# A change to a kernel

A Trainium2 kernel in raw Bass. Each change is traced through the code before it is run; then its result is given, and at the end why.

## The inputs

From the reference program:

~~~python
D_MODEL = 1024
BATCH = 1
SEQ = 256
DEPTH = 2
GRID_W = 64
CTX_LEN = 256
HEAD_DIM = 64
MIX_WIDTH = D_MODEL
N_MIX_HEADS = MIX_WIDTH // HEAD_DIM
N_DIR = 2
RET_HEADS = N_MIX_HEADS // 4
RET_WIDTH = RET_HEADS * HEAD_DIM
RET_CHUNK = 128
GDN_HEADS = N_MIX_HEADS // 4
GDN_WIDTH = GDN_HEADS * HEAD_DIM
GDN_CHUNK = 64
GDN_CONV = 5
SWA_HEADS = N_MIX_HEADS - RET_HEADS - GDN_HEADS
SWA_KV_HEADS = SWA_HEADS // 4
SWA_GROUP = SWA_HEADS // SWA_KV_HEADS
SWA_WIDTH = SWA_HEADS * HEAD_DIM
SWA_KV_WIDTH = SWA_KV_HEADS * HEAD_DIM
WINDOW = 128
ATTN_BLOCK = 128
ROPE_BASE = 10000.0
RET_COLS = 4 * RET_WIDTH
GDN_COLS = 4 * GDN_WIDTH + 2 * N_DIR * GDN_HEADS
SWA_COLS = SWA_WIDTH + 2 * SWA_KV_WIDTH
IN_COLS = RET_COLS + GDN_COLS + SWA_COLS
DENSE_FF = 2816
N_EXPERTS = 8
TOP_K = 2
EXPERT_FF = 3584
MOE_BLOCK = 128
N_DENSE_LAYERS = (DEPTH + 1) // 2
N_MOE_LAYERS = DEPTH // 2
EPS = 1e-6
kernel_name = 'hybrid_retention_deltanet_swa_moe_dit'
~~~

The reference program's inputs, by name, type and shape:

~~~text
x: float32 [1, 256, 1024]
c: float32 [1, 1024]
ctx: float32 [1, 256, 1024]
c_ctx: float32 [1024]
ada_w: float32 [2, 1024, 6144]
ada_b: float32 [2, 6144]
norm1_g: float32 [2, 1024]
w_in: float32 [2, 1024, 2832]
ret_decay: float32 [2, 2, 4]
ret_gn_g: float32 [2, 256]
gdn_conv_w: float32 [2, 5, 768]
gdn_a_log: float32 [2, 2, 4]
gdn_dt_bias: float32 [2, 2, 4]
gdn_norm_g: float32 [2, 64]
swa_sink: float32 [2, 8]
w_out: float32 [2, 1024, 1024]
norm2_g: float32 [2, 1024]
ffn_w1: float32 [1, 1024, 2816]
ffn_w3: float32 [1, 1024, 2816]
ffn_w2: float32 [1, 2816, 1024]
router_w: float32 [1, 1024, 8]
moe_w1: float32 [1, 8, 1024, 3584]
moe_w3: float32 [1, 8, 1024, 3584]
moe_w2: float32 [1, 8, 3584, 1024]
final_g: float32 [1024]
~~~

## The kernel

This version passes the check below. Parts that the changes do not touch are left out, as marked.

~~~python
from contextlib import ExitStack
import numpy as np
import concourse.bass as bass
from concourse import mybir
F32 = mybir.dt.float32
I32 = mybir.dt.int32
ALU = mybir.AluOpType
ACT = mybir.ActivationFunctionType
AX_X = mybir.AxisListType.X
P = 128
D = 1024
DT = D // P
CTX = 256
LAT = 256
TOK = CTX + LAT
TT = TOK // P
HD = 64
SCALE = HD ** -0.5
# ... lines 19 to 40 left out
UNITS = 8
# ... lines 42 to 110 left out
        self.sems, self.count, self.at = {}, {}, {}
# ... lines 112 to 115 left out
    def mark(self, name, key, n=1):
        self.count[name] = self.count.get(name, 0) + n
        assert (name, key) not in self.at, (name, key)
        self.at[name, key] = self.count[name]
        return self.sem(name), n
    def when(self, name, key):
        if self.known is None:
            return self.sem(name), 1
        return self.sem(name), self.known.at[name, key]
    def note(self, name, key, value):
        assert (name, key) not in self.at, (name, key)
        self.at[name, key] = value
    def noted(self, name, key, default):
        return self.at.get((name, key), default) if self.known is None else self.known.at[name, key]
def build(nc, A, out, ctab, known):
    ctx = ExitStack()
    with ctx:
        L = Ledger(nc, ctx, known)
        mark, when = L.mark, L.when
        def sb(name, n, dt=F32):
            return ctx.enter_context(nc.sbuf_tensor(name, [P, n], dt))
        ring = sb("ring", NSLOT * SLOT)
# ... lines 138 to 150 left out
        rows = sb("rows", 64)
# ... lines 152 to 154 left out
        def const(name, i=None):
            o, n = CONST[name]
            return table[:, o:o + n] if i is None else table[:, o + i * CHUNK:o + (i + 1) * CHUNK]
# ... lines 158 to 168 left out
        carve.at = SLOT
        rqk, rv, sq, skd, sv, decay, smask, sc, pr, pt, krot, taps = carve(
            arena, (2048, 1024, 2048, 1024, 512, 2048, 3072, 1024, 1024, 1024, 512, 1024))
        oraw2, osq2, odev2 = ([x[:, i * 512:(i + 1) * 512] for i in range(2)] for x in (sc, pr, pt))
        rqk = rqk.rearrange("p (c n) -> p c n", c=4)
        rv = rv.rearrange("p (t n) -> p t n", t=TT)
        sq = sq.rearrange("p (c n) -> p c n", c=4)
        skd = skd.rearrange("p (c n) -> p c n", c=2)
        sv = sv.rearrange("p (t n) -> p t n", t=TT)
        assert carve.at <= 5 * SLOT
        carve.at = 0
# ... lines 180 to 186 left out
        def prob(i, nk):
            at = i % UNITS * 512
            return arena[:, at:at + nk]
# ... lines 190 to 217 left out
        def window_pairs(l):
            return [(m, t) for m in range(4) for t in range(0 if l == 0 else 2, TT)]
        def pair_cols(j):
            return slice(2 * j % UNITS, 2 * j % UNITS + 2)
# ... lines 222 to 226 left out
        def growth(h):
            return grp(sc, h % 2)
        LATE = [("z", 1, 0), ("z", 1, 1), ("rg", 1, 0), ("rg", 1, 1)] + [("rv", 1, t) for t in range(TT)]
# ... lines 230 to 247 left out
        def blocks(f):
            v = slot(where["up", f]).rearrange("p (h k w m n) -> p h k w m n", h=2, k=4, w=2, m=2)
# ... lines 250 to 254 left out
        def down_block(half, p):
            n = FF_PARTS[half][1] - FF_PARTS[half][0]
            v = slot(where["down", half, p])[:, 0:n * 2 * P].rearrange("p (k j i n) -> p k j i n", j=2, i=2, n=P)
# ... lines 258 to 271 left out
        IN_PAIRS = [("gqk", 0), ("gqk", 1), ("gvz", 0), ("gvz", 1), ("sq", 0), ("sq", 1), ("rqk", 0), ("rqk", 1), ("rvg", 1)]
# ... lines 273 to 275 left out
        def in_blocks(i):
            name, q = IN_PAIRS[i]
            w = kslot(where[name, 0])
# ... lines 279 to 286 left out
        def in_dst(i, m, n):
            name, q = IN_PAIRS[i]
# ... lines 289 to 291 left out
            to = zgate if name == "gvz" else rgate if name == "rvg" else sq if name == "sq" else rqk
# ... lines 293 to 334 left out
        mx, nmx, rsm, es, den = (sml(UNITS) for _ in range(5))
        lgt, lsum, l256, ln1, ealog = sml(8), sml(4), sml(8), sml(4), sml(8)
        sink8 = sml(8)
# ... lines 338 to 362 left out
        def step_decay(n):
# ... lines 364 to 366 left out
            return x[:, :, 0:2].unsqueeze(3).broadcast_to([P, 2, 2, HD])
# ... lines 368 to 371 left out
        where = {}
        def load(key, s, pieces):
            loads.append((key, s, pieces))
            where[key] = s
        def wtile(ap, c0, n):
            return ap[:, c0:c0 + n].rearrange("(k p) n -> p k n", p=P)
        def kslot(s, n=512):
            return slot(s)[:, 0:DT * n].rearrange("p (k n) -> p k n", k=DT)
        def first_ada(s):
            return slot(s).rearrange("p (k n) -> p k n", k=4)
        def load_ada(l, n, s):
            load(("ada", l, n), s, [(kslot(s), wtile(A["ada_w"][l], n * 512, 512))])
        for l in range(2):
            if l == 0:
                for i in range(4):
                    m, h = divmod(i, 2)
                    load(("ada_first", m, h), 3 + i,
                         [(first_ada(3 + i), wtile(A["ada_w"][0], m * 1024, 1024)[:, 4 * h:4 * h + 4, :])])
            W = A["w_in"][l]
            for n, (name, c0) in enumerate((("gqk", 1024), ("gvz", 1536), ("kvab", None), ("sq", 2064),
                                            ("rqk", 0), ("rvg", 512))):
                at = (2, 1, 0, 2, 0, 0)[n] if l else n % 3
                v = kslot(at)
                if name == "kvab":
                    pieces = [(v[:, :, 0:256], wtile(W, 2576, 256)), (v[:, :, 256:272], wtile(W, 2048, 16))]
                else:
                    pieces = [(v, wtile(W, c0, 512))]
                load((name, l), at, pieces)
            if l == 0:
                for i, (la, n) in enumerate([(0, n) for n in range(4, 12)] + [(1, n) for n in range(12)]):
                    load_ada(la, n, i % 2)
            for n in range(2):
                load(("wo", l, n), n, [(kslot(n), wtile(A["w_out"][l], n * 512, 512))])
            if l == 0:
                s = 3
                for half, (f0, f1) in enumerate(FF_PARTS):
                    for f in range(f0, f1, 2):
                        v = kslot(s)
# ... lines 410 to 489 left out
        def filled(key):
            return mark(f"bank_full{L.at['bank', key]}", key)
        def bank(key):
            return psum[L.noted("bank", key, 0)]
        def full(key):
            return when(f"bank_full{L.noted('bank', key, 0)}", key)
# ... lines 496 to 498 left out
            return L.sem(f"bank_read{L.noted('bank', key, 0)}"), 1
        def drained(key):
            return L.sem(f"bank_read{L.noted('bank', key, 0)}"), L.noted("turn", key, 1)
        def weights(key):
            return when(f"slot_full{where[key]}", key)
# ... lines 504 to 508 left out
            def step(ins):
                n[0] += 1
                ins.then_inc(sem, 1)
            def settle():
                eng.wait_ge(sem, n[0])
            return step, settle
        @block.sync
        def _(sp):
# ... lines 517 to 521 left out
            for key, s, pieces in loads:
                if key == ("sq", 0):
# ... lines 524 to 591 left out
        def _(pe):
            rot = [0]
            ada_bank = [None]
            def product(key, banks=range(8)):
                banks = [b for b in banks if b != ada_bank[0]]
                rot[0] += 1
                return open_bank(pe, key, banks[rot[0] % len(banks)])
            def mm(o, w, x, start=True, stop=True):
                return nc.tensor.matmul(o, w, x, start=start, stop=stop)
# ... lines 601 to 607 left out
            def ada_first():
# ... lines 609 to 615 left out
                for c in range(4):
                    ins = mm(psum[5][32 * c:32 * c + 32, :], condv[:, 4 * half + c, 6 - 2 * j:38 - 2 * j],
                             first_ada(where[piece])[:, c, i % 2 * 512:(i % 2 + 1) * 512], i == 0, i == 7)
# ... lines 619 to 624 left out
            def ada(count):
                for _ in range(count):
# ... lines 627 to 638 left out
                    for c in range(4):
                        k = 4 * half + c
                        ins = mm(psum[5][32 * c:32 * c + 32, :], condv[:, k, 6 - 2 * j:38 - 2 * j],
                                 kslot(where["ada", l, n])[:, k, :], (j, half) == (0, 0), (j, half) == (3, 1))
# ... lines 643 to 686 left out
                    ins = mm(o[:, t * P:(t + 1) * P], rstd[:, t:t + 1].to_broadcast([P, P]), ident)
                ins.then_inc(*filled(("rstd", n)))
            def by_channel(key, w, c, x, lo=0, ks=range(DT), banks=range(8)):
                o = product(key, banks)
# ... lines 691 to 698 stand in the diff
            late_at = [0]
            def late_half():
                i, half = divmod(late_at[0], 2)
                late_at[0] += 1
# ... lines 703 to 707 left out
                o, w = psum[L.at["bank", key]], kslot(where[source])
                for k in range(4 * half, 4 * half + 4):
                    if name == "rv":
# ... lines 711 to 756 left out
                fill_frees(("gqk", 0), ("q3", 1))
            def project_first():
                first_in_pairs()
                turn_vectors(1)
# ... lines 761 to 767 stand in the diff
                        for t in range(TT):
                            by_token(("vab", 0, t), w, P, 144, t)
                        fill_frees(("kvab", 0), ("vab", 0, TT - 1))
                    if q == 0 or name == "rvg":
# ... lines 772 to 779 stand in the diff
            def project(l):
                if l == 0:
                    project_first()
                    return
                project_by_half()
                for name in ("kvab", "sq", "rqk"):
                    pe.wait_ge(*weights((name, l)))
                    w = kslot(where[name, l])
                    if name == "kvab":
                        keys = [(("sk", l), 0)]
                    else:
                        keys = [((name, l, c), c) for c in range(4)]
                    for key, c in keys:
                        keys_values = name == "kvab" or name == "rqk" and c >= 2
                        by_channel(key, w, c, hT, 0 if keys_values else CTX)
                    if name == "kvab":
                        for t in range(TT):
# ... lines 797 to 818 stand in the diff
                        o = product(("pt", l, j, p), banks)
                        for k in range(2 if pairs[j][1] < 2 else 4):
                            ins = turn(o[:, k * P:(k + 1) * P], prob(2 * j + p, 512)[:, k * P:(k + 1) * P])
                        ins.then_inc(*filled(("pt", l, j, p)))
                def values(j):
                    m, t = pairs[j]
                    key = so_key(l, m)
                    if t == pairs[0][1] and not (l and m % 2):
# ... lines 827 to 829 left out
                    nk = 2 if t < 2 else 4
                    for p in range(2):
                        pe.wait_ge(*drained(("pt", l, j, p)))
                    for k in range(nk):
                        for p in range(2):
                            ins = mm(o[p * HD:p * HD + HD, at:at + P],
                                     sv[:, k, (m // 2) * HD:(m // 2) * HD + HD],
                                     pT(j, p)[:, k * P:(k + 1) * P], k == 0, k == nk - 1)
# ... lines 838 to 845 stand in the diff
                        ada(1)
                    if (l, j) == (0, 12):
                        ada_turn(0, 1)
                    if 0 <= j - LAG < len(pairs):
                        turn_probs(j - LAG)
                    if l and j < len(LATE):
                        late_half()
                    if len(pairs) <= j < len(pairs) + (2 if l else 3):
                        retention_scores(l, 0, j - len(pairs))
                    if 0 <= j - LAG - 1 < len(pairs):
                        values(j - LAG - 1)
                    if j == len(pairs):
# ... lines 858 to 868 left out
            def retention_scores(l, i, part):
                if (i, part) == (0, 0):
                    for c in range(4):
                        pe.wait_ge(*when("rqk_ready", (l, c)))
                    for t in range(TT):
                        pe.wait_ge(*drained(("rv", l, t)))
                o = [product(("rs", l, 2 * i + p, part), range(6)) for p in range(2)]
                qs = slice(0, CTX) if part == 2 else slice(CTX, TOK)
                for j in range(2):
                    kt = j if part != 1 else 2 + j
                    for p in range(2):
                        hp = slice(p * HD, p * HD + HD)
                        ins = mm(o[p][:, j * 256:(j + 1) * 256], rqk[hp, 2 + i, kt * P:(kt + 1) * P], rqk[hp, i, qs])
                        if j:
                            ins.then_inc(*filled(("rs", l, 2 * i + p, part)))
            def retention(l):
                parts, lo = (2 if l else 3), needed(l)
                def values(i):
# ... lines 887 to 891 left out
                    for j in range(2 if l == 0 else 0):
                        for p in range(2):
                            h = 2 * i + p
                            mm(o[p * HD:p * HD + HD, 0:CTX], rv[:, j, h * HD:h * HD + HD],
                               smk(h, 2)[:, j * 256:(j + 1) * 256], j == 0, j == 1)
                    for j in range(4):
                        for p in range(2):
                            h = 2 * i + p
                            ins = mm(o[p * HD:p * HD + HD, CTX:TOK], rv[:, j, h * HD:h * HD + HD],
# ... lines 901 to 921 left out
            def head_scale(which, l, squared, banks):
                tiles = range(needed(l) // P, TT)
                o = product((which + "var", l), banks)
# ... lines 925 to 933 left out
                for i in range(2):
                    o = product((which + "scale", l, i), banks)
                    for t in tiles:
                        for q in range(2):
                            ins = mm(o[q * HD:(q + 1) * HD, t * P:(t + 1) * P],
                                     hroot[:, t, i, q:q + 1].to_broadcast([P, HD]), ident)
# ... lines 940 to 963 left out
            def between(l, n, part):
# ... lines 965 to 978 left out
                w = kslot(where["wo", l, n // 4])
# ... lines 980 to 984 left out
            CHUNKS = (slice(0, CHUNK), slice(CHUNK, P))
            def delta(l):
# ... lines 987 to 1005 left out
                for t in range(TT):
# ... lines 1007 to 1013 left out
                    for a in range(parts):
                        for i in range(2):
                            for c in range(2):
                                ts = slice(t * P + c * CHUNK, t * P + (c + 1) * CHUNK)
                                for p in range(2):
                                    hp = slice(p * HD, p * HD + HD)
                                    if a:
                                        ins = mm(o[p][CHUNKS[c], 256 + i * CHUNK:256 + (i + 1) * CHUNK],
                                                 qkT[hp, 2 + i, ts], qkT[hp, i, ts])
                                    else:
                                        ins = mm(o[p][CHUNKS[c], 0:256].rearrange("p (d i n) -> p d i n", d=2, i=2)[:, :, i, :],
                                                 qkT[hp, 2 + i, ts], gBetas(t, i, c)[hp])
# ... lines 1026 to 1050 left out
                for d in range(2):
                    w = [product(("w", l, d, c), R6) for c in range(2)]
                    for t in range(TT):
                        pe.wait_ge(*when("inverse", (l, t)))
                        pe.wait_ge(*when("rhs", (l, d, t)))
                        for i in range(2):
                            for c, cs in enumerate(CHUNKS):
                                for p in range(2):
                                    h = 2 * i + p
                                    at = t * P + i * CHUNK
                                    ins = mm(w[c][p * HD:p * HD + HD, at:at + CHUNK],
                                             grp(gRW[d], t, 256)[cs, h * HD:h * HD + HD], head(gTT(d, t), h)[cs, :])
                                    if (t, i, p) == (TT - 1, 1, 1):
                                        ins.then_inc(*filled(("w", l, d, c)))
                for j in range(4):
                    u = product(("u", l, j), R6)
                    for h in range(4):
                        hs = slice(h * HD, h * HD + HD)
                        for half in range(2):
                            for d in range(2):
                                t, c = steps(d)[2 * j + half]
                                cs = CHUNKS[c]
                                at = half * 256 + h * HD
                                ins = mm(u[cs, at:at + HD], head(gTT(d, t), h)[cs, :], grp(gRU[d], t, 256)[cs, hs])
# ... lines 1075 to 1078 left out
                for n in range(8):
# ... lines 1080 to 1088 left out
                    for i in range(2):
                        for d, (t, c) in enumerate(at_step):
                            at = t * P + i * CHUNK
                            for p in range(2):
                                hp = slice(p * HD, p * HD + HD)
                                ins = mm(o[p][CHUNKS[c], i * HD:(i + 1) * HD], grp(gW[d], c)[hp, at:at + CHUNK],
                                         states[hp, d, i, :])
# ... lines 1096 to 1098 left out
                    for d, (t, c) in enumerate(at_step):
# ... lines 1100 to 1105 left out
                        for i in range(2):
                            at = i * P + c * CHUNK
                            for p in range(2):
                                hp = slice(p * HD, p * HD + HD)
                                ins = mm(psum[6 + d][hp, at:at + CHUNK], states[hp, d, i, :],
                                         grp(gQ[d], t, 256)[hp, at:at + CHUNK], i == 0, False)
# ... lines 1112 to 1119 left out
                    for i in range(2):
                        for d, (t, c) in enumerate(at_step):
                            cs = CHUNKS[c]
                            for p in range(2):
                                hs = slice((2 * i + p) * HD, (2 * i + p + 1) * HD)
                                ins = mm(o[d][p * HD:p * HD + HD, i * HD:(i + 1) * HD], grp(gKD[d], t, 256)[cs, hs],
# ... lines 1126 to 1130 left out
                    for i in range(2):
                        for d, (t, c) in enumerate(at_step):
# ... lines 1133 to 1136 left out
                            for p in range(2):
                                h = 2 * i + p
                                ins = mm(psum[6 + d][p * HD:p * HD + HD, at:at + CHUNK],
# ... lines 1140 to 1342 left out
                return L.sem(f"bank_full{L.at['bank', key]}"), L.at[f"bank_full{L.at['bank', key]}", key]
# ... lines 1344 to 1440 left out
            def item(u, deferred):
# ... lines 1442 to 1449 left out
                def up(kind, c):
                    bank0 = 0 if kind == "w1" else 2
                    n = width(c)
                    for b in parts(c):
                        nk = DT // len(parts(c))
# ... lines 1455 to 1577 left out
        def _(act):
# ... lines 1579 to 1586 left out
            def vectors(l):
# ... lines 1588 to 1596 left out
                for p in range(2):
                    act.dma_start(vrows[V_GDNG:V_GDNG + 1, l * P + p * HD:l * P + (p + 1) * HD],
# ... lines 1599 to 1609 left out
            def late_rows():
                vectors(1)
                for l in range(2):
                    for i, src in enumerate((A["ret_decay"][l].rearrange("d h -> (d h)"),
                                             A["gdn_a_log"][l].rearrange("d h -> (d h)"),
                                             A["gdn_dt_bias"][l].rearrange("d h -> (d h)"), A["swa_sink"][l])):
                        act.dma_start(rows[:, 32 * l + 8 * i:32 * l + 8 * i + 8], src.partition_broadcast(P))\
# ... lines 1617 to 1656 left out
            def norm_by_half():
                ctx_cols, lat_cols = slice(0, CTX), slice(CTX, TOK)
# ... lines 1659 to 1668 left out
                for k in range(4):
                    square(k, slice(0, TOK), drained(("wo", 0, k)), "square", (1, k))
# ... lines 1671 to 1695 left out
            def norm_after_ffn():
                ctx_cols, lat_cols = slice(0, CTX), slice(CTX, TOK)
# ... lines 1698 to 1729 left out
            def project(l):
# ... lines 1731 to 1739 left out
                if l == 0:
                    first_products(2, len(IN_PAIRS))
# ... lines 1742 to 1754 left out
                step(fn(lgt, rows[:, r:r + 8], ACT.Exp))
                step(fn(ealog, rows[:, r + 8:r + 16], ACT.Exp))
# ... lines 1757 to 1772 left out
            def window(l):
                pairs = window_pairs(l)
                def turned(j):
                    nk = CTX if pairs[j][1] < 2 else TOK
                    for p in range(2):
                        key = ("pt", l, j, p)
                        act.wait_ge(*full(key))
                        fn(pT(j, p)[:, 0:nk], bank(key)[:, 0:nk], ACT.Copy).then_inc(*read(key))
# ... lines 1781 to 1787 left out
                            .then_inc(*read(key))
                    else:
                        fn(oT[:, 4 + m, :], bank(key)[:, :], ACT.Copy).then_inc(*read(key))
                for j in range(len(pairs) + LAG + 2):
                    done = j - LAG - 2
                    if l and done >= 0 and pairs[done][1] == TT - 1:
                        out_tile(pairs[done][0])
                    if (l, j) == (0, 8):
                        ada_rows(0, 1)
                    if j < len(pairs):
                        m, t = pairs[j]
                        nk = CTX if t < 2 else TOK
                        act.wait_ge(*when("scored", (l, j)))
                        for p in range(2):
                            i = 2 * j + p
                            one_col = slice(i % UNITS, i % UNITS + 1)
                            if i >= UNITS:
                                act.wait_ge(*full(("pt", l, j - UNITS // 2, p)))
                            fn(prob(i, nk), bank(("sc", l, j, p))[:, 0:nk], ACT.Exp, scale=SCALE, bias=nmx[:, one_col],
                               accum_out=rsm[:, one_col]).then_inc(*read(("sc", l, j, p)))
                        cols = pair_cols(j)
                        fn(es[:, cols], es[:, cols], ACT.Exp).then_inc(*mark("exped", (l, j)))
# ... lines 1810 to 1814 left out
                    if (l, j) == (0, len(pairs) + 2):
                        ada_rows(0, 2)
                    if 0 <= j - LAG < len(pairs):
                        turned(j - LAG)
                    if l == 0 and done >= 0 and pairs[done][1] == TT - 1:
                        out_tile(pairs[done][0])
# ... lines 1821 to 1862 left out
            def delta(l):
# ... lines 1864 to 1878 left out
                def right_sides(t, d):
                    for h in range(4):
                        at, hs = 16 * d + 4 * t + h, slice(h * HD, h * HD + HD)
                        step(fn(grp(gRW[d], t, 256)[:, hs], tok[:, t, 256 + h * HD:256 + h * HD + HD], ACT.Copy,
                                scale=bgf[:, at:at + 1]))
                        ins = fn(grp(gRU[d], t, 256)[:, hs], tok[:, t, 512 + h * HD:512 + h * HD + HD], ACT.Copy,
# ... lines 1885 to 2044 left out
        def _(dve):
            v = nc.vector
            step, settle = stepper(dve, "dve_step")
            def halves(lo):
                return ([(slice(0, CTX), 1)] if lo == 0 else []) + [(slice(CTX, TOK), 0)]
# ... lines 2050 to 2057 left out
            def ada(l, g):
# ... lines 2059 to 2061 left out
                ms = slice(16 * g, 16 * g + 16)
# ... lines 2063 to 2079 left out
            def router_parts():
# ... lines 2081 to 2090 left out
                v.reduce_sum(shift_row, shift_prod.rearrange("p (k e) -> p e k", k=DT), AX_X)\
# ... lines 2092 to 2124 left out
            def in_weight_sums(i, js=(1, 2, 3, 4)):
                name, _ = IN_PAIRS[i]
                (a11, a12), (a21, a22) = in_blocks(i)
                terms = {1: (a21, a22, ALU.add), 2: (in_w(i, 1), a11, ALU.subtract), 3: (a11, a21, ALU.subtract),
                         4: (a12, in_w(i, 2), ALU.subtract)}
# ... lines 2130 to 2142 left out
            def in_x_sums(js):
                terms = {1: (xblock(0, 1), xblock(0, 0)), 2: (xblock(1, 1), in_x(1)),
                         3: (xblock(1, 1), xblock(0, 1)), 4: (xblock(1, 0), in_x(2))}
                for j in js:
# ... lines 2147 to 2155 left out
                    v.tensor_tensor(in_x(j), a, b, ALU.subtract).then_inc(*mark("xcomb", ("in", j)))
# ... lines 2157 to 2173 left out
            def rope_in_place(dst, name, mkey):
                x = dst[:, CTX:TOK]
                step(v.tensor_tensor(tmpA[:, 0:LAT], x, const("cos"), ALU.mult))
                for q in range(4):
                    o = slice(32 * q, 32 * q + 32)
                    i = slice(32 * (q ^ 1), 32 * (q ^ 1) + 32)
# ... lines 2180 to 2183 left out
            def rope(key, dst, name, mkey, lo=0):
# ... lines 2185 to 2189 left out
                for q in range(4):
                    o = slice(32 * q, 32 * q + 32)
                    i = slice(32 * (q ^ 1), 32 * (q ^ 1) + 32)
# ... lines 2193 to 2199 left out
            def in_pairs(lo, hi):
                for i in range(lo, hi):
                    if 1 < i + 1 < len(IN_PAIRS):
                        in_weight_sums(i + 1)
                    in_combine(i)
                    name, q = IN_PAIRS[i]
                    if name in ("sq", "rqk"):
                        pair_done(dve, i)
                        to, mkey = (sq, "sq_ready") if name == "sq" else (rqk, "rqk_ready")
                        for c in (2 * q, 2 * q + 1):
                            rope_in_place(to[:, c, :], mkey, (0, c))
            def project(l):
                if l == 0:
                    in_weight_sums(0, (1,))
                    in_x_sums((1,))
                    in_weight_sums(0, (2, 3, 4))
                    in_x_sums((2, 3, 4))
                    in_weight_sums(1)
                    in_pairs(0, 2)
# ... lines 2219 to 2224 stand in the diff
                        ins = v.tensor_copy(skd[p * HD:(p + 1) * HD, g, :], krot[g * HD:(g + 1) * HD, :])
                        if (g, p) != (1, 1):
                            step(ins)
                ins.then_inc(*mark("sk_ready", l))
# ... lines 2229 to 2235 left out
                for d in range(2):
                    ins = (v.tensor_tensor(
                        spz[:, 16 * d:16 * d + 16].rearrange("p (t h) -> p t h", t=TT),
                        ab.rearrange("p (t c) -> p t c", t=TT)[:, :, 4 * d:4 * d + 4],
# ... lines 2240 to 2246 stand in the diff
                    rope(("rqk", l, c), rqk[:, c, :], "rqk_ready", (l, c), needed(l) if c < 2 else 0)
                for t in range(0 if l else TT):
# ... lines 2249 to 2254 stand in the diff
                step(v.tensor_scalar(lgt, lgt, -1.0, None, ALU.mult))
                settle()
                step(v.reciprocal(beta, beta))
                step(v.tensor_tensor(lsum, lgt[:, 0:4], lgt[:, 4:8], ALU.add))
# ... lines 2259 to 2272 left out
                                       in1=tmpA[:, :], op0=ALU.mult, op1=ALU.add)\
                    .then_inc(*mark("decay_args", (l, h)))
            def decay_sums(l, h):
                m = dec(h)
# ... lines 2277 to 2308 stand in the diff
                    step(v.tensor_tensor(den[:, cols], rsm[:, cols], es[:, cols], ALU.add))
                    settle()
                    v.reciprocal(den[:, cols], den[:, cols]).then_inc(*mark("divisor", (l, j)))
                def late_copy(key):
                    name, _, c = key
                    dve.wait_ge(*full(key))
                    if name == "rv":
                        ins = v.tensor_copy(rv[:, c, :], bank(key)[:, 0:256])
# ... lines 2317 to 2327 stand in the diff
                        late_copy(LATE[j - 1])
                    if (l, j) == (0, 13):
                        ada(0, 1)
                    h, at = decay_step(l, j)
# ... lines 2332 to 2337 left out
            def retention(l):
# ... lines 2339 to 2343 left out
                v.tensor_tensor(kdf, gex[:, 32:64], gex[:, 0:32], ALU.subtract).then_inc(*mark("gate_sums", l))
                def masked(h, part):
                    key = ("rs", l, h, part)
                    dve.wait_ge(*full(key))
                    v.scalar_tensor_tensor(out=smk(h, part), in0=bank(key)[:, :], scalar=SCALE,
                                           in1=dec(h)[:, 0:512] if part == 0 else dec(h)[:, 512:1024],
                                           op0=ALU.mult, op1=ALU.mult).then_inc(*read(key))
                def gate_factors():
                    dve.wait_ge(*when("gate_sums_exp", l))
                    step(v.tensor_tensor(bgf, beta, gex[:, 0:32], ALU.mult))
                    for p in range(2):
                        for c in range(2):
                            hp = slice(p * HD, (p + 1) * HD)
                            step(v.tensor_copy(
                                sdec.rearrange("p (g c i) -> p g c i", c=2, i=2)[hp, :, c, :],
                                gex[:, 64 + 32 * c:96 + 32 * c].rearrange("p (g i q) -> p g i q", i=2, q=2)[hp, :, :, p]))
                    settle()
                    v.tensor_copy(mx[:, 1:2], gcs[:, 0:1]).then_inc(*mark("decays", l))
# ... lines 2362 to 2370 left out
                cols = slice(needed(l), TOK)
# ... lines 2372 to 2379 left out
            def head_inverse(which, l, base, name):
                t0 = needed(l) // P
                cols = slice(needed(l), TOK)
# ... lines 2383 to 2394 left out
            def delta_prepare(l):
                for t in range(TT):
# ... lines 2397 to 2400 left out
                    v.reduce_sum(ssq[:, 8 * t:8 * t + 8],
                                 (tmpA, tmpB)[t % 2][:, :].rearrange("p (h n) -> p h n", n=HD), AX_X)\
# ... lines 2403 to 2407 left out
                step(v.tensor_scalar(qs, qs, SCALE, None, ALU.mult))
                settle()
                for t in range(TT):
                    dve.wait_ge(*drained(("ct", l, t, 0)))
                    x = tok[:, t, 0:512].rearrange("p (h n) -> p h n", n=HD)
                    v.tensor_tensor(x, x, ssq[:, 8 * t:8 * t + 8].unsqueeze(2).broadcast_to([P, 8, HD]), ALU.mult)\
                        .then_inc(*mark("qk_unit", (l, t)))
            def scaled(dst, src, f, at):
                return v.tensor_tensor(dst.rearrange("p (h n) -> p h n", h=4), src.rearrange("p (h n) -> p h n", h=4),
                                       f[:, at:at + 4].unsqueeze(2).broadcast_to([P, 4, HD]), ALU.mult)
            def delta(l):
# ... lines 2419 to 2427 left out
                for t, d in BOTH:
# ... lines 2429 to 2431 left out
                    v.tensor_tensor(grp(gP1[d], t, 256).rearrange("p (h n) -> p h n", h=4),
                                    bank(key)[:, 0:256].rearrange("p (h n) -> p h n", h=4),
                                    gcs[:, at:at + 4].unsqueeze(2).broadcast_to([P, 4, CHUNK]), ALU.subtract)\
# ... lines 2435 to 2458 left out
                for t in range(TT):
                    dve.wait_ge(*when("MT", (l, 0, t)))
                    v.tensor_tensor(gS(t)[:, 256:512].rearrange("p (h n) -> p h n", h=4),
                                    const("eye").unsqueeze(1).broadcast_to([P, 4, CHUNK]),
                                    gMT(0, t).rearrange("p (h n) -> p h n", h=4), ALU.subtract)\
# ... lines 2464 to 2472 left out
                for lv in range(1, 6):
                    cols = slice(256 if lv == 5 else 0, 512)
                    for t in range(TT):
# ... lines 2476 to 2478 left out
                        v.tensor_tensor(x, x, bank(key)[:, cols], ALU.subtract).then_inc(*read(key))
# ... lines 2480 to 2492 left out
                for n in range(8):
                    at_step = [steps(d)[n] for d in range(2)]
                    dve.wait_ge(*drained(("u", l, n // 2)))
                    for p in range(2):
                        key = ("vn", l, n, p)
                        dve.wait_ge(*full(key))
                        v.tensor_tensor(by_parity[:, :, p, :], gU(n).rearrange("p (i q n) -> p i q n", i=2, q=2)[:, :, p, :],
                                        bank(key)[:, 0:P].rearrange("p (i n) -> p i n", i=2), ALU.subtract)\
# ... lines 2501 to 2526 left out
            def delta_finish(l):
# ... lines 2528 to 2531 left out
                v.tensor_copy(mx[:, 2:3], gcs[:, 0:1]).then_inc(*mark("delta_out", l))
# ... lines 2533 to 2559 left out
            def norm_by_half():
                ctx_cols, lat_cols = slice(0, CTX), slice(CTX, TOK)
# ... lines 2562 to 2597 left out
                for h in range(2):
# ... lines 2599 to 2605 left out
                    if h == 0:
                        dve.wait_ge(*when("mod", (1, 3)))
                        v.tensor_tensor(xcomb(1), xblock(0, 1), xblock(0, 0), ALU.subtract).then_inc(*mark("xcomb", 1))
# ... lines 2609 to 2611 left out
                v.tensor_tensor(xcomb(2), xblock(1, 1), xcomb(1), ALU.subtract).then_inc(*mark("xcomb", 2))
# ... lines 2613 to 2635 left out
            def hid_sums(f, pair):
                dve.wait_ge(*when("hid", f))
                x = [pair[:, i * CTX:(i + 1) * CTX] for i in range(4)]
                for i, a, b in ((1, x[1], x[0]), (3, x[3], x[1]), (2, x[3], hid_comb(f, 1)), (4, x[2], hid_comb(f, 2))):
                    if i in (2, 4):
                        dve.wait_ge(*when("hid_comb", (f, i // 2)))
                    v.tensor_tensor(hid_comb(f, i), a, b, ALU.subtract).then_inc(*mark("hid_comb", (f, i)))
# ... lines 2643 to 2675 left out
            def ffn():
                def input_sums():
                    dve.wait_ge(*when("xcomb", 2))
                    for i, a, b in ((3, xblock(1, 1), xblock(0, 1)), (4, xblock(1, 0), xcomb(2))):
                        v.tensor_tensor(xcomb(i), a, b, ALU.subtract).then_inc(*mark("xcomb", i))
# ... lines 2681 to 3064 left out
        def _(pool):
# ... lines 3066 to 3094 left out
            def window(l):
                for j, (m, t) in enumerate(window_pairs(l)):
                    pool.wait_ge(*when("divisor", (l, j)))
                    for p in range(2):
                        i = 2 * j + p
                        x = prob(i, CTX if t < 2 else TOK)
                        g.tensor_scalar(x, x, den[:, i % UNITS:i % UNITS + 1], None, ALU.mult)\
                            .then_inc(*mark("probs", (l, j, p)))
# ... lines 3103 to 3184 left out
~~~

## The check

Each version is built for the chip and then run in the instruction-level simulator with its race detector on. The run must end, and the outputs must be finite and agree with the reference within bounds. A version can fail by a data race, a semaphore race, a deadlock, NaN or inf, wrong values, a read of memory that it has not written, or a refusal by the build. The simulator fills memory that was never written with NaN and refuses most reads of bytes that still belong to an earlier tile.

## Change 1, to the kernel above

~~~diff
--- before.py
+++ after.py
@@ -691,8 +691,8 @@
                 for k in ks:
                     ins = mm(o[:, lo:TOK], w[:, k, c * P:(c + 1) * P], x[:, k, lo:TOK], k == ks[0], k == ks[-1])
                 ins.then_inc(*filled(key))
-            def by_token(key, w, c0, n, t):
-                o = product(key)
+            def by_token(key, w, c0, n, t, banks=range(8)):
+                o = product(key, banks)
                 for k in range(DT):
                     ins = mm(o[:, 0:n], hT[:, k, t * P:(t + 1) * P], w[:, k, c0:c0 + n], k == 0, k == DT - 1)
                 ins.then_inc(*filled(key))
@@ -761,7 +761,7 @@
                 for i, (name, q) in enumerate(IN_PAIRS):
                     if i < 2:
                         continue
-                    if name == "sq" and q == 0:
+                    if name == "rqk" and q == 0:
                         pe.wait_ge(*weights(("kvab", 0)))
                         w = kslot(where["kvab", 0])
                         by_channel(("sk", 0), w, 0, hT)
@@ -772,8 +772,12 @@
                         pe.wait_ge(*weights((name, 0)))
                     in_pair(i)
                     if name == "rvg":
+                        for j in range(2):
+                            score_tile(0, j, range(5))
                         for t in range(TT):
-                            by_token(("rv", 0, t), kslot(where[name, 0]), 0, 256, t)
+                            by_token(("rv", 0, t), kslot(where[name, 0]), 0, 256, t, (5, 6, 7))
+                            if t == 1:
+                                score_tile(0, 2, range(5))
                         fill_frees((name, 0), ("rv", 0, TT - 1))
                     elif q:
                         fill_frees((name, 0), ("q3", i))
@@ -797,22 +801,22 @@
                             key = ("vab", l, t)
                             by_token(key, w, P, 144, t)
                     fill_frees((name, l), key)
+            def score_tile(l, j, banks):
+                m, t = window_pairs(l)[j]
+                nk = CTX if t < 2 else TOK
+                if j == 0:
+                    pe.wait_ge(*drained(("sk", l)))
+                    for c in range(4):
+                        pe.wait_ge(*when("sq_ready", (l, c)))
+                    pe.wait_ge(*when("sk_ready", l))
+                o = [product(("sc", l, j, p), banks) for p in range(2)]
+                for p in range(2):
+                    hp = slice(p * HD, p * HD + HD)
+                    mm(o[p][:, 0:nk], sq[hp, m, t * P:(t + 1) * P], skd[hp, m // 2, 0:nk])\
+                        .then_inc(*filled(("sc", l, j, p)))
             def window(l):
                 pairs = window_pairs(l)
                 banks = range(5) if l else range(6)
-                def scores(j):
-                    m, t = pairs[j]
-                    nk = CTX if t < 2 else TOK
-                    if j == 0:
-                        pe.wait_ge(*drained(("sk", l)))
-                        for c in range(4):
-                            pe.wait_ge(*when("sq_ready", (l, c)))
-                        pe.wait_ge(*when("sk_ready", l))
-                    o = [product(("sc", l, j, p), banks) for p in range(2)]
-                    for p in range(2):
-                        hp = slice(p * HD, p * HD + HD)
-                        mm(o[p][:, 0:nk], sq[hp, m, t * P:(t + 1) * P], skd[hp, m // 2, 0:nk])\
-                            .then_inc(*filled(("sc", l, j, p)))
                 def turn_probs(j):
                     for p in range(2):
                         pe.wait_ge(*when("probs", (l, j, p)))
@@ -838,8 +842,8 @@
                     if t == TT - 1 and (l == 0 or m % 2):
                         ins.then_inc(*filled(key))
                 for j in range(len(pairs) + LAG + 1):
-                    if j < len(pairs):
-                        scores(j)
+                    if (3 if l == 0 else 0) <= j < len(pairs):
+                        score_tile(l, j, banks)
                     if l and j < len(LATE):
                         late_half()
                     if l == 0 and j < 17 and j != 8:
@@ -2219,6 +2223,7 @@
                     vectors(1)
                     in_pairs(2, 4)
                     dve.wait_ge(*when("table_in", "all"))
+                    in_pairs(4, 6)
                 rope(("sk", l), krot, "sk_rot", l)
                 for g in range(2):
                     for p in range(2):
@@ -2240,7 +2245,10 @@
                         rows[:, 32 * l + 16 + 4 * d:32 * l + 20 + 4 * d].unsqueeze(1).broadcast_to([P, TT, 4]), ALU.add))
                     ins.then_inc(*mark("gate_args", l if d else (l, 0)))
                 if l == 0:
-                    in_pairs(4, len(IN_PAIRS))
+                    in_pairs(6, len(IN_PAIRS))
+                    window_sinks(l)
+                    scored(l, 0)
+                    scored(l, 1)
                 for c in range(4 if l else 0):
                     rope(("sq", l, c), sq[:, c, :], "sq_ready", (l, c), needed(l))
                 for c in range(4 if l else 0):
@@ -2249,6 +2257,8 @@
                     key = ("rv", l, t)
                     dve.wait_ge(*full(key))
                     v.tensor_copy(rv[:, t, :], bank(key)[:, 0:256]).then_inc(*read(key))
+                    if t == 1:
+                        scored(l, 2)
                 dve.wait_ge(*when("gate_exps", l))
                 step(v.scalar_tensor_tensor(out=gl, in0=spz, scalar=0.0, in1=spl, op0=ALU.max, op1=ALU.add))
                 step(v.tensor_scalar(beta, beta, 1.0, None, ALU.add))
@@ -2277,32 +2287,35 @@
                 dve.wait_ge(*when("decays_exp", (l, h)))
                 step(v.tensor_tensor(m[:, 512:1024], m[:, 512:1024], const("diag2"), ALU.mult))
                 step(v.tensor_tensor(m[:, 0:512], m[:, 0:512], growth(h), ALU.add))
+            def scored(l, j):
+                m, t = window_pairs(l)[j]
+                nk = CTX if t < 2 else TOK
+                cols = pair_cols(j)
+                for p in range(2):
+                    i = 2 * j + p
+                    b = bank(("sc", l, j, p))
+                    dve.wait_ge(*full(("sc", l, j, p)))
+                    if t >= 2:
+                        far = slice(640 - 128 * t, 768 - 128 * t)
+                        step(v.tensor_tensor(b[:, far], b[:, far],
+                                             const("band")[:, 128:256] if t == 2 else const("band")[:, 256:384],
+                                             ALU.add))
+                        settle()
+                    step(v.reduce_max(mx[:, i % UNITS:i % UNITS + 1], b[:, 0:nk], AX_X))
+                settle()
+                if j >= UNITS // 2:
+                    for p in range(2):
+                        dve.wait_ge(*when("probs", (l, j - UNITS // 2, p)))
+                step(v.scalar_tensor_tensor(out=nmx[:, cols], in0=mx[:, cols], scalar=-SCALE,
+                                            in1=sink8[:, 2 * m:2 * m + 2], op0=ALU.mult, op1=ALU.min))
+                settle()
+                v.tensor_tensor(es[:, cols], nmx[:, cols], sink8[:, 2 * m:2 * m + 2], ALU.subtract)\
+                    .then_inc(*mark("scored", (l, j)))
+            def window_sinks(l):
+                step(v.tensor_scalar(sink8, rows[:, 32 * l + 24:32 * l + 32], -1.0, None, ALU.mult))
+                settle()
             def window(l):
                 pairs = window_pairs(l)
-                def scored(j):
-                    m, t = pairs[j]
-                    nk = CTX if t < 2 else TOK
-                    cols = pair_cols(j)
-                    for p in range(2):
-                        i = 2 * j + p
-                        b = bank(("sc", l, j, p))
-                        dve.wait_ge(*full(("sc", l, j, p)))
-                        if t >= 2:
-                            far = slice(640 - 128 * t, 768 - 128 * t)
-                            step(v.tensor_tensor(b[:, far], b[:, far],
-                                                 const("band")[:, 128:256] if t == 2 else const("band")[:, 256:384],
-                                                 ALU.add))
-                            settle()
-                        step(v.reduce_max(mx[:, i % UNITS:i % UNITS + 1], b[:, 0:nk], AX_X))
-                    settle()
-                    if j >= UNITS // 2:
-                        for p in range(2):
-                            dve.wait_ge(*when("probs", (l, j - UNITS // 2, p)))
-                    step(v.scalar_tensor_tensor(out=nmx[:, cols], in0=mx[:, cols], scalar=-SCALE,
-                                                in1=sink8[:, 2 * m:2 * m + 2], op0=ALU.mult, op1=ALU.min))
-                    settle()
-                    v.tensor_tensor(es[:, cols], nmx[:, cols], sink8[:, 2 * m:2 * m + 2], ALU.subtract)\
-                        .then_inc(*mark("scored", (l, j)))
                 def normalize(j):
                     cols = pair_cols(j)
                     dve.wait_ge(*when("exped", (l, j)))
@@ -2317,11 +2330,11 @@
                     else:
                         ins = v.tensor_copy((zgate if name == "z" else rgate)[:, c, CTX:TOK], bank(key)[:, CTX:TOK])
                     ins.then_inc(*read(key))
-                step(v.tensor_scalar(sink8, rows[:, 32 * l + 24:32 * l + 32], -1.0, None, ALU.mult))
-                settle()
+                if l:
+                    window_sinks(l)
                 for j in range(len(pairs) + 1):
-                    if j < len(pairs):
-                        scored(j)
+                    if (3 if l == 0 else 0) <= j < len(pairs):
+                        scored(l, j)
                     if j:
                         normalize(j - 1)
                     if l and 1 <= j <= len(LATE):
~~~

### Trace

**Step 1. Hunks in order.**
- `by_token` gains a `banks` argument, passed to `product`.
- PE `project_first`: the kvab block ("sk", "vab") moves from before pair 4 (sq, q 0) to before pair 6 (rqk, q 0).
- PE at rvg: score tiles 0 and 1 in banks 0-4, rv tokens in banks 5-7, score tile 2 after token t = 1.
- PE `scores` becomes `score_tile(l, j, banks)`, and window(0) starts scoring at j = 3.
- DVE `project(0)`: `in_pairs(4, 6)` before the sk rope, `in_pairs(6, 9)` after the gates, then sinks, `scored` 0 and 1, and `scored` 2 after rv copy 1.
- DVE `scored` and `window_sinks` leave `window`; the layer 0 window starts at j = 3.

**Step 2. Names and layer 1.** `score_tile(l, j, banks)` takes its pair from `window_pairs(l)[j]`, the list the old closure used. In layer 1, `(3 if l == 0 else 0) <= j` gives j = 0 up, and `if l: window_sinks(l)` keeps the sinks. In layer 0 each j from 0 to 19 is scored once: 0, 1, 2 in the projection and 3..19 in the window, on PE and on DVE. `mark` asserts unique keys, and no key repeats. The "scored" increments still come in the order 0, 1, 2, 3.

**Step 3. Does the kvab move agree between engines?** PE order is now pairs 2, 3, 4, 5, sk, vab 0..3, pairs 6, 7, 8. DVE order is `in_pairs(2, 4)`, table wait, `in_pairs(4, 6)`, `rope(("sk", l), ...)`, the gate work, `in_pairs(6, 9)`. The two match. ACT has a single `first_products(2, len(IN_PAIRS))`, and its order over pairs is unaltered. The line that drains vab lies in lines left out; the `ab` reads that follow are DVE's, between the two in_pairs calls, which fits.

**Step 4. Weight slots.** `at = n % 3` gives gqk 0, gvz 1, kvab 2, sq 0, rqk 1, rvg 2. `in_pairs(4, 6)` at i = 5 calls `in_weight_sums(6)`, needing rqk in slot 1, the slot gvz held; gvz ends at pair 3. Could that wait on kvab? No, kvab sits in slot 2. At i = 7, `in_weight_sums(8)` needs rvg in slot 2, which kvab frees by `fill_frees(("kvab", 0), ("vab", 0, TT - 1))`. PE issues that before pair 6, so there is no cycle. PE keeps slot 2's kvab intact through pairs 4 and 5, because rvg's load is tied to that later free.

**Step 5. Operands of the first scores.** `score_tile(0, 0)` waits for sk drained, all four `sq_ready` and `sk_ready`. DVE marks sq_ready in `in_pairs(4, 6)` and sk_ready just after, both before it needs the scores. The waits survived the move. Tile 0 is (m 0, t 0) and tile 1 is (0, 1), each nk = 256; tile 2 is (0, 2), nk = 512, one full bank. All 512 columns are written before `reduce_max` reads them.

**Step 6. Banks by hand.** Let `rot` be r before the scores. Tiles 0 and 1 take r+1..r+4 mod 5: four distinct banks in 0-4. Token 0 takes rot r+5 and token 1 r+6, both mod 3 over banks 5-7. Tile 2 takes r+7 and r+8 mod 5, equal to r+2 and r+3: the banks of ("sc",0,0,1) and ("sc",0,1,0). Is this an overwrite? `product` goes through `open_bank`, whose body is left out; `bank_read` is the semaphore on which the earlier reader reports. The readers are ACT's Exp calls, `.then_inc(*read(("sc", l, j, p)))`. So tile 2 waits for ACT to reach window j = 0 and j = 1. If `ada_bank[0]` is 5, the rv list shrinks to (6, 7), still legal and disjoint from the score banks.

**Step 7. Does that wait close a cycle?** DVE runs `scored` 0 and `scored` 1 right after pair 8, before any rv copy, so neither needs tile 2. Neither reaches the probs wait, since `j >= UNITS // 2` means j >= 4. ACT's Exp for i = 0..3 has i < 8, so it does not wait for "pt". ACT must first leave `project(0)`: its gate exponentials need `gate_args`, which DVE marks before `in_pairs(6, ...)`. DVE's `gate_exps` wait stands after `scored(l, 2)`. What ACT does in the rest of its projection, and between its j = 0 and j = 1 Exps, is in lines left out. A wait there on `decay_args`, which DVE can mark only after `scored(l, 2)`, would close a cycle; no printed line shows one. The suspicion stays unproven.

**Step 8. The rv tokens.** Tokens 2 and 3 take rot r+9 and r+10. Mod 3, token 2 shares token 1's bank. It waits for DVE's copy of token 1, which precedes `scored(l, 2)` on DVE. PE issues tile 2 before token 2 and DVE reads them in that order too. `fill_frees` for rvg stays after token 3, so slot 2 is not refilled early.

**Step 9. Sinks and the table.** `window_sinks(0)` reads `rows[:, 24:32]` earlier than before. DVE's gate_args already read `rows[:, 16:24]` further up; ACT's loop issues all these DMAs together. The exact wait is in lines left out. If one shared semaphore is waited to its full count, the sinks are covered too. `scored(0, 2)` needs `const("band")`, closed by the `table_in` wait. The `sink8` write settles before use: the Trainium skill, in its VectorE page, warns that a DRAIN does not make a same-engine read-after-write safe, and `step`/`settle` supply the semaphore wait between sinks, `mx`, `nmx` and `es`.

**Step 10. Earlier Exp writes.** ACT may now write `prob(0..3)`, arena columns 0..2047, while PE still makes rv tokens and DVE copies into `rv`. The buffers rqk, rv, sq and skd begin at `carve.at = SLOT`. `prob` spans 8 × 512 = 4096 columns, which is DT × 512 for one weight slot, so it stays below them. Any pair sums there were read by pairs that PE finished before the scores; matmuls complete in program order, as the Trainium skill says of TensorE. DVE's `in_combine(8)` also precedes `scored`.

**Step 11. PSUM collisions.** DVE adds the band into a score bank only after `full`; ACT reads it only after "scored". rv tokens live in banks 5-7, apart from those. Window tiles from j = 3 use the usual rotation with the same drain rule.

**Step 12. Weighing.** No fault is visible in the printed lines. The riskiest new access is tile 2 reusing two score banks before DVE leaves its projection. What closes it is that `scored(l, 0)` and `scored(l, 1)` precede the rv copies and ACT's Exps report `read(("sc", l, j, p))`. The residual risk is a hidden ACT wait giving a deadlock, then the rows wait. The forecast is a pass.

Verdict before the run: it passes the check (chance of passing: 72 in 100).

### Result

The version failed with a data race.

~~~text
RaceCondition: Single-core race (core 0)
WRITE(ring) without proper synchronization with prior op READ(ring) which is PE instruction #383, but this WRITE is only synchronized with PE instructions through #372.
Prior Instruction I-2607 :  PE Matmult wait:S[bank_read5]>=10 out=[dt.float32@bank5_set:[[512, 128], [1, 256]]] in=[dt.float32@ring_set+8192:[[28672, 128], [1, 256]], dt.float32@hT_set+128:[[4096, 128], [1, 128]]] start_tensor_calc=True stop_tensor_calc=False tile_size=(128, 128) tile_position=(0, 0) 
Current Instruction I-18384 : ACT Activation wait:S[scored]>=1 out=[dt.float32@ring_set+8192:[[28672, 128], [1, 256]], dt.float32@small_set+528:[[616, 128], [1, 1]]] in=[dt.float32@bank2_set:[[512, 128], [1, 256]], dt.float32@small_set+520:[[616, 128], [1, 1]], 0.125, 0] func=ActivationFunctionType.Exp  update:S[bank_read2]++1
~~~

## Trying a fix

The current instruction is ACT's first Exp, released by `S[scored]>=1`, writing `ring_set+8192`; PE #383, the unordered reader, takes the same columns as `by_token` weights. Its `hT_set+128` is token t = 1. A slot has 4096 columns, so 8192 starts slot 2: `prob(0)` lies in the slot of rvg (`n % 3` = 2), which step 10 overlooked. Formerly "scored" followed all rv tokens; scoring before the `by_token` loop removed that order. Exps 0 to 3 overwrite k = 0..3. ACT must therefore wait for the last token's matmul. Alone, that deadlocks: tile 2, ahead of tokens 2 and 3, reuses two score banks that those Exps release. Tile 2 must follow the tokens, in banks 6 and 7, which DVE's copies release, and its DVE half must follow those copies.

~~~diff
--- before.py
+++ after.py
@@ -777,7 +777,6 @@
                         for t in range(TT):
                             by_token(("rv", 0, t), kslot(where[name, 0]), 0, 256, t, (5, 6, 7))
-                            if t == 1:
-                                score_tile(0, 2, range(5))
                         fill_frees((name, 0), ("rv", 0, TT - 1))
+                        score_tile(0, 2, (6, 7))
                     elif q:
                         fill_frees((name, 0), ("q3", i))
@@ -1803,4 +1802,6 @@
                         nk = CTX if t < 2 else TOK
                         act.wait_ge(*when("scored", (l, j)))
+                        if (l, j) == (0, 0):
+                            act.wait_ge(*full(("rv", 0, TT - 1)))
                         for p in range(2):
                             i = 2 * j + p
@@ -2258,5 +2259,5 @@
                     dve.wait_ge(*full(key))
                     v.tensor_copy(rv[:, t, :], bank(key)[:, 0:256]).then_inc(*read(key))
-                    if t == 1:
+                    if t == TT - 1:
                         scored(l, 2)
                 dve.wait_ge(*when("gate_exps", l))
~~~

Matmuls complete in order, so token 3's increment covers every rvg read before any Exp writes. PE now reaches tile 2 needing only DVE's rv copies, which precede `scored(0, 2)`, and DVE copies need no Exp, so these waits form no cycle. New risks are a left-out later user of banks 6 and 7 that expects them free before ACT's Exp 2, and a second race from the early scores. The printed bank rules favour a pass. Chance of passing: 77 in 100.

The patched version passed the check.

The run found no race in the patched order, and it ended; it was not run on a chip. The patch cures the fault: the first Exp waits for token 3's matmul. It gives up overlapping the Exps with the rv tokens, and tile 2's place between them. The deadlock claim rests on the left-out `open_bank`, a guess; no run tried the ACT wait alone. The try's "Tile 2 must follow the tokens" is too strict. Ahead of tokens 2 and 3 it would only need banks that no held-back Exp has to release, and those tokens would then have to stay out of its banks. Tile 2 could also be left to the window, starting at j = 2. No run tried either of these.

## Why change 1 failed

A write needs an order after every earlier reader of its bytes. In the kernel before the change all rv matmuls preceded the scores, so the chain of score matmul, "scored" and Exp supplied it.

Chip: harm. The overview of the Trainium skill calls unsynchronised access a real hazard. In the failing version tokens 2 and 3 even follow the overwrite (likely; `open_bank` is not printed).

The trace in hindsight. Step 10 failed. It tested `prob` against rqk, rv, sq and skd and concluded "so it stays below them". Of arena's first slot it considered only pair sums, never the rvg weights. Step 4 had already written "rvg 2", and step 8 closed slot 2 with "not refilled early", counting DMA loads but not ACT's writes.

The printed code pointed to the overlap. `carve.at = SLOT` leaves one arena slot ahead of rqk, and the carve is bounded by `5 * SLOT`. `first_ada` pieces reach slot 6. Loads during the layer 0 window, `load_ada(la, n, i % 2)`, avoid slot 2. These suggest that the window's probabilities own it.

Step 6 even found that tile 2 waits for ACT's Exps of tiles 0 and 1, and step 8 put token 2 behind tile 2. Both followed banks only, not the `prob` writes of those Exps. Step 12 then called tile 2's bank reuse the riskiest new access and forecast a pass; the access that failed was the first Exp's write to `prob`.

Step 2 also miscounted, without bearing on the fault: `window_pairs(0)` has 4 × 4 = 16 pairs, so j runs from 0 to 15 and the window scores 3..15, not 3..19.

The failing run and the patched one do not settle all of the deadlock left open in step 7. The failing run stopped at the race, and the patched version takes tile 2 out of the score banks, so it no longer waits there for those Exps.

To carry over. When a consumer stage is started before the last products of the stage ahead, map every buffer its whole chain writes, including other engines' outputs such as `prob`, onto every operand that those later products still read, weight slots included. A slot's free signal guards only against the writers that wait for it, directly or through a chain of waits.
